# A change to a kernel

A Trainium2 kernel in Tile. Each change is traced through the code before it is run; then its result is given, and at the end why.

## The inputs

From the reference program:

~~~python
D_MODEL = 1024
BATCH = 1
SEQ = 512
DEPTH = 2
DEC_BATCH = 8
DEC_SEQ = 8
PAST_LEN = 2048
PAGE_SIZE = 128
N_A_LAYERS = DEPTH // 2
N_B_LAYERS = DEPTH - N_A_LAYERS
EXPAND = 2
D_INNER = EXPAND * D_MODEL
A_HEAD_K = 128
A_HEADS = D_INNER // A_HEAD_K
A_HEAD_V = D_INNER // A_HEADS
A_CHUNK = 32
B_HEAD_DIM = 64
B_HEADS = D_INNER // B_HEAD_DIM
B_KV_HEADS = B_HEADS // 8
B_GROUP = B_HEADS // B_KV_HEADS
WINDOW = 128
KV_WIDTH = 2 * B_KV_HEADS * B_HEAD_DIM
EPS = 1e-6
F32 = jnp.float32
kernel_name = 'yoco_hgrn2_swa_sink_step'
_drawn_inputs = setup_inputs
def setup_inputs(seed: int = 0) -> dict:
    key = jax.random.key(seed)
    ks = jax.random.split(key, 17)
    nrm = lambda k, shape, s=1.0: s * jax.random.normal(k, shape, F32)
    wb = min(WINDOW, PAST_LEN)
    return {
        'x_prompt': nrm(ks[0], (BATCH, SEQ, D_MODEL)),
        'x_sample': nrm(ks[1], (DEC_BATCH, DEC_SEQ, D_MODEL)),
        'state_hgrn': nrm(ks[2], (N_A_LAYERS, DEC_BATCH, A_HEADS, A_HEAD_K, A_HEAD_V), 0.3),
        'cache_kv_window': nrm(ks[3], (DEC_BATCH, wb, 2, B_KV_HEADS, B_HEAD_DIM)),
        'w_in_a': nrm(ks[4], (N_A_LAYERS, D_MODEL, 4 * D_INNER), D_MODEL ** -0.5),
        'w_out_a': nrm(ks[5], (N_A_LAYERS, D_INNER, D_MODEL), D_INNER ** -0.5),
        'norm_a': 1.0 + nrm(ks[6], (N_A_LAYERS, D_MODEL), 0.02),
        'onorm_a': 1.0 + nrm(ks[7], (N_A_LAYERS, A_HEAD_V), 0.02),
        'lower_bounds_a': 1.0 + nrm(ks[8], (N_A_LAYERS, D_INNER), 0.5),
        'norm_kv': 1.0 + nrm(ks[9], (D_MODEL,), 0.02),
        'w_kv': nrm(ks[10], (D_MODEL, KV_WIDTH), D_MODEL ** -0.5),
        'w_in_b': nrm(ks[11], (N_B_LAYERS, D_MODEL, 2 * D_INNER), D_MODEL ** -0.5),
        'w_out_b': nrm(ks[12], (N_B_LAYERS, D_INNER, D_MODEL), D_INNER ** -0.5),
        'norm_b': 1.0 + nrm(ks[13], (N_B_LAYERS, D_MODEL), 0.02),
        'sinks_b': nrm(ks[14], (N_B_LAYERS, B_HEADS)),
        'norm_f': 1.0 + nrm(ks[15], (D_MODEL,), 0.02),
    }
def setup_inputs(seed=0):
    import zlib
    import numpy as np
    out = dict(_drawn_inputs(seed))
    spreads = {}
    factors = {'state_hgrn': 2.936,
     'onorm_a': 5.14,
     'norm_kv': 2.845,
     'norm_b': 8.0,
     'sinks_b': 7.788,
     'norm_f': 2.846}
    for name, (base, spread) in spreads.items():
        noise = np.random.default_rng([zlib.crc32(name.encode()), seed]).standard_normal(out[name].shape)
        drawn = base * np.exp(spread * noise) if base else spread * noise
        out[name] = jnp.asarray(drawn.astype(out[name].dtype))
    for name, factor in factors.items():
        out[name] = (out[name] * factor).astype(out[name].dtype)
    return out
~~~

## The kernel

This version passes the check below. Parts that the changes do not touch are left out, as marked.

~~~python
import itertools
import math
from contextlib import ExitStack
import concourse.bass as bass
import concourse.tile as tile
from concourse import mybir
from concourse._compat import with_exitstack
from concourse.masks import make_identity
F32 = mybir.dt.float32
F32R = mybir.dt.float32r
I32 = mybir.dt.int32
U8 = mybir.dt.uint8
AF = mybir.ActivationFunctionType
ALU = mybir.AluOpType
PSUM = bass.MemoryType.PSUM
P = 128
D = 1024
KT = D // P
LP = 512
DB = 8
DL = 8
LS = DB * DL
T = LP + LS
HN = T // 2
DI = 2048
NH = 16
NC = LP // P
NHB = 32
HD = 64
NG = 4
EPS = 1e-6
NEG = -1e30
CLAMP = 20.0
SHIFT = 2.0 ** 14
TINY = 2.0 ** -62
LO_DVE = 2
LO_B = 0
LOB = 'b'
OL_POOL = False
EARLY = 100
EARLYB = 100
EARLYI = 400
BOOST = 800
SUM_POOL = (1, 2, 3, 4, 5)
FILL = 2
PSMB = 3
ASK = (3, 4, 5, 6, 7, 8, 10)
VB = 1
EXTRA = 4
LAG = 2
RAW = "d"
SGP = True
WIDE = ()
GAIN = 0
CACHE = 7
W = 192
SILU_POOL = True
SCALE = "vpvp"
PACE = (0.59, 0.59, 0.59, 0.45)
LASTN = 2
SAMPLE = (0, 2, 4, 6, 8, 10, 12)
TAIL = "q6 g6 q7 g7 O4 o6"
ORDER = "g0 q1 g1 q2 g2 q3 O0 g3 q4 g4 q5 O2 g5 " + TAIL
VD = 1
LOWB = 1
GATE_POOL = False
LAG0 = 1
NORM_POOL = (2,)
def view(t, dims, off=0, p0=0, np_=None):
    a = t if isinstance(t, bass.AP) else t[:, :]
    pd = a.ap[0]
    return bass.AP(
        tensor=a.tensor,
        offset=a.offset + p0 * pd[0] + off,
        ap=[[pd[0], pd[1] if np_ is None else np_]] + [list(d) for d in dims],
    )
# ... lines 77 to 102 left out
):
    nc = tc.nc
    act, dve, pool, pe, sp = nc.scalar, nc.vector, nc.gpsimd, nc.tensor, nc.sync
    act.preload_act_table_set("natural_log_exp_and_others")
    cst = ctx.enter_context(tc.tile_pool(name="cst", bufs=1))
    wts = ctx.enter_context(tc.tile_pool(name="wts", bufs=2))
    res = ctx.enter_context(tc.tile_pool(name="res", bufs=1))
    pactx = ctx.enter_context(ExitStack())
    ps = {
        "m": pactx.enter_context(tc.tile_pool(name="psm", bufs=2, space=PSUM)),
        "x": pactx.enter_context(tc.tile_pool(name="psx", bufs=4, space=PSUM)),
    }
    def misc(name):
        return ps["x"].tile([P, 512], F32, tag="x", name=name)
    def main(name):
        return ps["m"].tile([P, 2, 512], F32, tag="m", name=name)
    def half(name):
        return ps["m"].tile([P, 512], F32, tag="m", name=name)
    def early(by=EARLY):
        return tc.high_priority(offset=by)
    ident = cst.tile([P, P], F32, name="ident")
    make_identity(nc, ident)
    ones = cst.tile([P, P], F32, name="ones")
    dve.memset(ones, 1.0)
    eps_c = cst.tile([P, 1], F32, name="eps_c")
    dve.memset(eps_c, EPS)
    stx = ctx.enter_context(ExitStack())
    stp = stx.enter_context(tc.tile_pool(name="start", bufs=1))
    gall = stp.tile([P, D], F32, name="gall")
    xts = []
    def tokens(i, pair=(x_prompt, x_sample)):
        return pair[0][0, i * P : (i + 1) * P, :] if i < 4 else pair[1].rearrange("b t d -> (b t) d")
    for i in range(5):
        n = P if i < 4 else LS
        xt = stp.tile([P, D], F32, name=f"xt{i}")
# ... lines 138 to 141 left out
    vecs = stp.tile([64, P], F32, name="vecs")
# ... lines 143 to 155 left out
    vT = cst.tile([P, 64], F32, name="vT")
    def vec(name, i):
        r, _ = vcol[name]
        return vT[:, r + i : r + i + 1]
    hT = res.tile([P, KT, T], F32, name="hT")
    xhi = res.tile([P, KT, T], F32R, name="xhi")
    xlo = res.tile([P, KT, T], F32R, name="xlo")
    def split_weights(src, name, parts=None):
        n = src.shape[1] * src.shape[2]
        raw = wts.tile([P, 1024], F32, tag="raw", name=f"raw_{name}", bufs=3)
        sp.dma_start(raw[:, :n].rearrange("p (a c) -> p a c", a=src.shape[1]), src)
        hi, lo = parts or [wts.tile([P, 1024], F32R, tag=t, name=f"{t}_{name}") for t in ("whi", "wlo")]
        act.copy(hi[:, :n], raw[:, :n])
        c = n * (LO_B if name[0] in LOB else LO_DVE) // 8
        for eng, r in ((dve, slice(0, c)), (pool, slice(c, n))):
            if r.start < r.stop:
                eng.tensor_tensor(lo[:, r], raw[:, r], hi[:, r].bitcast(F32), ALU.subtract)
        return hi, lo
    def product_cols(pm, whi, wlo, x, c0, c1, width=P, w0=0, nk=KT):
        terms = [(k, w, i) for w, i in ((whi, 0), (whi, 1), (wlo, 0)) for k in range(nk)]
        for n, (k, w, i) in enumerate(terms):
            pe.matmul(
                pm[:, : c1 - c0],
                w[:, k * width + w0 : k * width + w0 + P],
                x(k)[i][:, c0:c1],
                start=n == 0,
                stop=n == len(terms) - 1,
            )
    def product_half(pm, whi, wlo, x, j, width=P, w0=0, nk=KT):
        product_cols(pm, whi, wlo, x, j * HN, (j + 1) * HN, width, w0, nk)
    def product(pm, whi, wlo, xh, xl, width=P, c0=0, nk=KT, order=((0, 1),)):
        for js in order:
            for n, (w, x) in enumerate(((whi, xh), (whi, xl), (wlo, xh))):
                for k in range(nk):
                    for j in js:
                        pe.matmul(
                            pm[:, j, :HN],
                            w[:, k * width + c0 : k * width + c0 + P],
                            x(k, j),
                            start=n == 0 and k == 0,
# ... lines 196 to 199 left out
    def merged(steps, chunks, pace):
        done = due = 0
        for step in steps:
            ask = step if isinstance(step, int) else 0
            due += 0 if isinstance(step, int) else pace[step]
            while done + 1 <= due or done < ask:
                if next(chunks, None) == "wait":
                    assert done >= ask
                    break
                done += 1
        for _ in chunks:
            pass
    def xview(t):
        return lambda k, j: t[:, k, j * HN : (j + 1) * HN]
    def ps2(pm):
        return pm[:, :, :HN]
    def s2(t):
        return t.rearrange("p (j n) -> p j n", j=2)
    ssq = cst.tile([P, 5], F32, name="ssq")
    for i in range(5):
        n = P if i < 4 else LS
        junk = stp.tile([P, D], F32, tag="junk", name=f"junk{i}", bufs=2)
# ... lines 222 to 225 left out
    for i in range(5):
        n = P if i < 4 else LS
        q = ssq[:n, i : i + 1]
        xn = stp.tile([P, D], F32, name=f"xn{i}")
# ... lines 230 to 232 left out
        else:
            dve.scalar_tensor_tensor(xn[:n], xts[i][:n], q, gall[:n], ALU.mult, ALU.mult)
        r = slice(i * P, i * P + n)
        wide = main(f"px{i}") if i in WIDE else None
        for c in range(0, KT, 4):
            px = (wide[:, c // 4, :] if i in WIDE else misc(f"px{i}_{c}")).rearrange("p (k t) -> p k t", k=4)[:, :, :n]
            for k in range(4):
                pe.transpose(px[:, k, :], xn[:n, (c + k) * P : (c + k + 1) * P], ident[:n, :n])
            act.copy(xhi[:, c : c + 4, r], px)
            dve.tensor_tensor(xlo[:, c : c + 4, r], px, xhi[:, c : c + 4, r].bitcast(F32), ALU.subtract)
    def residual(i):
        n = P if i < 4 else LS
        xr = wts.tile([P, 1024], F32, tag="raw", name=f"xr{i}", bufs=3)
        sp.dma_start(xr[:n, :], tokens(i))
        for c in range(2):
            pt = misc(f"pr{i}_{c}").rearrange("p (k t) -> p k t", k=4)[:, :, :n]
            for k in range(4):
                pe.transpose(pt[:, k, :], xr[:n, (4 * c + k) * P : (4 * c + k + 1) * P], ident[:n, :n])
            (act.copy if c else dve.tensor_copy)(hT[:, 4 * c : 4 * c + 4, i * P : i * P + n], pt)
    pv = misc("pv")
    pe.transpose(pv[:, :64], vecs, ident[:64, :64])
    dve.tensor_copy(vT, pv[:, :64])
    r0 = vcol["lb"][0]
    praw = vT[:, r0 : r0 + NH]
    lbt = cst.tile([P, NH], F32, name="lbt")
    lbe = cst.tile([P, NH], F32, name="lbe")
# ... lines 259 to 263 left out
    ln1m = cst.tile([P, NH], F32, name="ln1m")
    lnlb = cst.tile([P, NH], F32, name="lnlb")
    lndf = cst.tile([P, NH], F32, name="lndf")
# ... lines 267 to 270 left out
    act.activation(lnlb, lnlb, AF.Ln)
    dve.tensor_scalar(lbe, lbt, 0.0, -1.0, ALU.is_gt, ALU.add)
    dve.tensor_scalar(lbe, lbe, -NEG, None, ALU.mult)
    dve.tensor_add(lnlb, lnlb, lbe)
    dve.tensor_sub(lndf, ln1m, lnlb)
    si = cst.tile([P, P], I32, name="si")
    ti = cst.tile([P, P], I32, name="ti")
    pool.iota(si, [[0, P]], base=0, channel_multiplier=1)
    pool.iota(ti, [[1, P]], base=0, channel_multiplier=0)
    m_hi = cst.tile([P, P], F32, name="m_hi")
    levels = {hh: cst.tile([P, P], U8, name=f"m{hh}u") for hh in (8, 0)}
    with tc.tile_pool(name="mtp", bufs=1) as mtp:
        xi = mtp.tile([P, P], I32, name="xi")
        xs = mtp.tile([P, P], I32, name="xs")
        dve.tensor_tensor(xi, si, ti, ALU.bitwise_xor)
        gt = mtp.tile([P, P], F32, name="gt")
        ge = mtp.tile([P, P], F32, name="ge")
        dve.tensor_tensor(gt, ti, si, ALU.is_gt)
        dve.tensor_tensor(ge, ti, si, ALU.is_ge)
        ftmp = mtp.tile([P, P], F32, name="ftmp")
        dve.tensor_scalar(m_hi, xi, 16, None, ALU.is_ge)
        dve.tensor_mul(m_hi, m_hi, gt)
        for hh, o in levels.items():
            dve.tensor_scalar(xs, xi, 3, None, ALU.logical_shift_right)
            dve.tensor_scalar(ftmp, xs, 1 if hh else 0, None, ALU.is_equal)
            dve.tensor_mul(o, ftmp, gt if hh else ge)
    bmask = cst.tile([P, 4], F32, name="bmask")
    bi = cst.tile([P, 4], I32, name="bi")
    pool.iota(bi, [[0, 4]], base=0, channel_multiplier=1)
    dve.tensor_scalar(bi, bi, 31, None, ALU.bitwise_and)
    dve.tensor_scalar(bi, bi, 3, None, ALU.logical_shift_right)
    dve.tensor_tensor(bmask, bi, ti[:, :4], ALU.is_equal)
    stx.close()
    def out_product(w_out, k0, ogs):
        nk = len(ogs)
        wd = 256 if nk > 2 else 512
        for mc in range(D // wd):
            src = w_out[0, k0 * P : (k0 + nk) * P, mc * wd : (mc + 1) * wd].rearrange("(k p) c -> p k c", p=P)
            whi, wlo = split_weights(src, f"o{k0}_{mc}")
            for c in range(wd // P):
                m = mc * (wd // P) + c
                pm = main(f"po{k0}_{m}")
                for _ in product(
# ... lines 314 to 318 left out
                    width=wd,
                    c0=c * P,
                    nk=nk,
                ):
# ... lines 323 to 327 left out
    def out_scaled(w_out, k0, ogs, gname, one):
        nk = len(ogs)
        wd = 256 if nk > 2 else 512
        for mc in range(D // wd):
            src = w_out[0, k0 * P : (k0 + nk) * P, mc * wd : (mc + 1) * wd].rearrange("(k p) c -> p k c", p=P)
            whi, wlo = split_weights(src, f"o{k0}_{mc}")
            for c in range(wd // P):
                m = mc * (wd // P) + c
                pm = main(f"po{k0}_{m}")
                for _ in product(
# ... lines 338 to 342 left out
                    width=wd,
                    c0=c * P,
                    nk=nk,
                ):
# ... lines 347 to 360 left out
    def out_last(w_out, k0, ogs, each, between):
# ... lines 362 to 364 left out
        for mc in range(nk):
            src = w_out[0, k0 * P : (k0 + nk) * P, mc * wd : (mc + 1) * wd].rearrange("(k p) c -> p k c", p=P)
            parts = [view(x, [[1, 1024]], off=1024 * mc) for x in (xhi[:, 0, :], xlo[:, 0, :])]
            ws.append(split_weights(src, f"o{k0}_{mc}", parts))
        for j in range(2):
# ... lines 370 to 377 left out
    def add_square(acc, one, j, m):
        r = slice(j * HN, (j + 1) * HN)
        if m == 0:
            act.activation(acc, hT[:, m, r], AF.Square)
        else:
            sq = one(f"nsq{j}_{m}")
            act.activation(sq, hT[:, m, r], AF.Square)
            dve.tensor_add(acc, acc, sq)
    def feature_norm(j):
        rt = rts[j]
        pss = misc(f"ss{j}")
        pe.matmul(pss[:, :HN], ones, rt, start=True, stop=True)
        act.activation(rt, pss[:, :HN], AF.Ln, bias=eps_c, scale=1.0 / D)
        act.activation(rt, rt, AF.Exp, scale=-0.5)
    def scaled(rt, gname, one, j):
        r = slice(j * HN, (j + 1) * HN)
        for k in range(KT):
            u = one(f"u_{gname}{k}_{j}")
            dve.scalar_tensor_tensor(u, hT[:, k, r], vec(gname, k), rt, ALU.mult, ALU.mult)
            act.copy(xhi[:, k, r], u)
            (dve if k % 2 else pool).tensor_tensor(xlo[:, k, r], u, xhi[:, k, r].bitcast(F32), ALU.subtract)
    ci = cache_kv_window.rearrange("b s k g d -> b s (k g d)")
    co = kvw_sample.rearrange("b s k g d -> b s (k g d)")
    rall = res.tile([P, T], F32, name="rall")
    rts = [rall[:, j * HN : (j + 1) * HN] for j in range(2)]
    with ExitStack() as actx:
        wk = actx.enter_context(tc.tile_pool(name="wk", bufs=1))
        ogp = actx.enter_context(tc.tile_pool(name="ogp", bufs=5))
        per = actx.enter_context(tc.tile_pool(name="per", bufs=1))
        rmask = per.tile([P, T], F32, name="rmask")
        dve.memset(rmask, 1.0)
        dve.memset(view(rmask, [[32, 16], [1, 1]]), 0.0)
        dve.memset(view(rmask, [[8, 8], [1, 1]], off=LP), 0.0)
        rmask4 = per.tile([P, 16], F32, name="rmask4")
        dve.memset(rmask4, 1.0)
        dve.memset(view(rmask4, [[4, 4], [1, 1]]), 0.0)
        Xs, Qz, att_s, T64, OFF = [], [], [], [], []
        for i in range(2):
            t = per.tile([P, T], F32, name=f"Xl{i}")
            dve.memset(t, 0.0)
            Xs.append(t)
            t = per.tile([P, DB, 16], F32, name=f"Qz{i}")
            dve.memset(t, 0.0)
            Qz.append(t)
            t = per.tile([LS, P], F32, name=f"atts{i}")
            dve.memset(t, 0.0)
            att_s.append(t)
            t = per.tile([P, NC, 4], F32, name=f"T64{i}")
            dve.memset(t, 0.0)
            T64.append(t)
            OFF.append(per.tile([P, 2, NC, 4], F32, name=f"OFF{i}"))
        def tt(name, tag="t", bufs=5):
            return wk.tile([P, T], F32, tag=tag, name=name, bufs=bufs)
        def log1pexp(ps, name):
            l = tt(f"l{name}")
            act.activation(s2(l), ps2(ps), AF.Abs)
            act.activation(l, l, AF.Exp, scale=-1.0)
            act.activation(l, l, AF.Ln, bias=1.0)
            return l
        def silu_arg(ps, x, name):
            l = tt(f"l{name}")
            act.activation(s2(l), ps2(ps), AF.Abs)
            (act.copy if RAW == "a" else dve.tensor_copy)(s2(x), ps2(ps))
            act.activation(l, l, AF.Exp, scale=-1.0)
            act.activation(l, l, AF.Ln, bias=1.0)
            dve.scalar_tensor_tensor(l, x, 0.0, l, ALU.min, ALU.subtract)
            act.activation(l, l, AF.Exp)
            return l
        def weights_in(h, part):
            c = part * DI + h * P
            return split_weights(w_in_a[0, :, c : c + P].rearrange("(k p) c -> p k c", p=P), f"a{h}_{part}")
        def head_main(h, st):
            KQ = wk.tile([P, 2, T], F32, tag="KQ", name=f"KQ{h}", bufs=2)
            NB = wk.tile([P, 2, T], F32, tag="NB", name=f"NB{h}", bufs=2)
# ... lines 452 to 487 left out
            iT = wk.tile([P, LP + 2 * P], F32, tag="iT", name=f"iT{h}", bufs=1)
# ... lines 489 to 504 left out
            yield
            pvt = misc(f"pvt{h}")
            for c in range(NC):
                pe.transpose(pvt[:, c * P : (c + 1) * P], iT[:, c * P : (c + 1) * P], ident)
            vt = wk.tile([P, NC, P], F32, tag="vt", name=f"vt{h}", bufs=2)
            act.copy(vt.rearrange("p c e -> p (c e)"), pvt)
            pvs = misc(f"pvs{h}")
            for half in range(2):
                pe.transpose(pvs[:, half * P : (half + 1) * P], iT[:, LP + half * P : LP + (half + 1) * P], ident)
            vst = wk.tile([P, 2 * P], F32R, tag="vst", name=f"vst{h}", bufs=1)
            vs = wk.tile([LS, P], F32, tag="vs", name=f"vs{h}", bufs=2)
            act.copy(vst, pvs[:, : 2 * P])
            for half in range(2):
                r = slice(32 * half, 32 * half + 32)
                act.copy(vs[r, :], pvs[r, half * P : (half + 1) * P])
            for r in (slice(32, 64), slice(96, 128)):
                dve.tensor_tensor(vst[r, :], pvs[r, : 2 * P], vst[r, :].bitcast(F32), ALU.subtract)
            vbs = []
            for half in range(2):
                t = wk.tile([P, 4, P], F32R, tag=f"vb{half}", name=f"vb{half}_{h}", bufs=VB)
                pool.tensor_tensor(
                    t,
                    view(vst.bitcast(F32), [[0, 4], [1, P]], off=half * P),
                    view(bmask, [[1, 4], [0, P]]),
                    ALU.mult,
# ... lines 530 to 532 left out
        def lvl(t, h, nblk):
            return view(t.rearrange("p a n -> p (a n)"), [[2 * h, nblk], [T + h, 2], [1, h]])
        def lref(t, h, nblk):
            return view(t.rearrange("p a n -> p (a n)"), [[2 * h, nblk], [T, 2], [0, h]], off=h - 1)
        def flat(t, h, nblk):
            return t[:, : 2 * h * nblk].rearrange("p (n s j) -> p n s j", s=2, j=h)
        def head_rec(h, st, outs):
# ... lines 540 to 542 left out
            b = NB[:, 1, :]
            off, t64 = OFF[i2], T64[i2]
            bend = view(b, [[32, 16], [0, 32]], off=31)
            dve.tensor_sub(
                NB[:, 0, :LP].rearrange("p (n j) -> p n j", j=32), bend, b[:, :LP].rearrange("p (n j) -> p n j", j=32)
            )
            dve.tensor_sub(
                NB[:, 0, LP:].rearrange("p (n j) -> p n j", j=8),
                view(b, [[8, 8], [0, 8]], off=LP + 7),
                b[:, LP:].rearrange("p (n j) -> p n j", j=8),
            )
            B = view(b, [[32, 16]], off=31)
            B4 = view(b, [[P, 4], [32, 4]], off=31)
            I4 = wk.tile([P, 16], F32, tag="I4", name=f"I4{h}", bufs=2)
            dve.tensor_tensor_scan(I4, rmask4, B, 0.0, ALU.mult, ALU.add)
            dve.tensor_sub(
                off[:, 0, :, :], view(I4, [[4, 4], [0, 4]], off=3), I4.rearrange("p (c j) -> p c j", j=4)
            )
            dve.tensor_sub(off[:, 1, :, :], I4.rearrange("p (c j) -> p c j", j=4), B4)
            dve.tensor_copy(
                view(t64.rearrange("p c j -> p (c j)"), [[4, 4], [3, 2]]), view(b, [[P, 4], [32, 2]], off=63)
            )
            G64 = wk.tile([P, LP], F32, tag="G", name=f"G64_{h}", bufs=4)
            for s in range(2):
                dve.tensor_add(
                    view(G64, [[P, 4], [32, 2], [1, 32]], off=64 * s),
                    view(NB[:, s, :], [[P, 4], [32, 2], [1, 32]], off=64 * s),
                    view(t64.rearrange("p c j -> p (c j)"), [[4, 4], [1, 2], [0, 32]], off=2 * s),
                )
            act.activation(G64, G64, AF.Exp)
            dve.tensor_mul(flat(G64, 64, 4), flat(G64, 64, 4), lvl(KQ, 64, 4))
            G32 = wk.tile([P, LP], F32, tag="G", name=f"G32_{h}", bufs=4)
            act.activation(flat(G32, 32, 8), lvl(NB, 32, 8), AF.Exp)
            dve.tensor_mul(flat(G32, 32, 8), flat(G32, 32, 8), lvl(KQ, 32, 8))
            Gs = {64: G64, 32: G32}
            for hh in (16, 8):
                nb = LP // (2 * hh)
                G = wk.tile([P, LP], F32, tag="G", name=f"G{hh}_{h}", bufs=4)
                dve.tensor_sub(flat(G, hh, nb), lvl(NB, hh, nb), lref(NB, hh, nb))
                act.activation(G, G, AF.Exp)
                dve.tensor_mul(flat(G, hh, nb), flat(G, hh, nb), lvl(KQ, hh, nb))
                Gs[hh] = G
            X = Xs[i2]
            KL = wk.tile([P, 2, T], F32, tag="KL", name=f"KL{h}", bufs=1)
            act.activation(KL[:, 0, :], X, AF.Exp, scale=-1.0)
            act.activation(KL[:, 1, :], X, AF.Exp)
            for s, f in ((0, 1.0 / SHIFT), (1, SHIFT)):
                dve.scalar_tensor_tensor(KL[:, s, :], KL[:, s, :], f, KQ[:, s, :], ALU.mult, ALU.mult)
            E = wk.tile([P, 2, T], F32, tag="E", name=f"E{h}", bufs=1)
            for s in range(2):
                dve.tensor_add(
                    E[:, s, :LP].rearrange("p (n j) -> p n j", j=32),
                    NB[:, s, :LP].rearrange("p (n j) -> p n j", j=32),
                    view(off.rearrange("p s c j -> p (s c j)"), [[1, 16], [0, 32]], off=16 * s),
                )
            act.activation(E[:, :, :LP], E[:, :, :LP], AF.Exp)
            act.activation(E[:, :, LP:], NB[:, :, LP:], AF.Exp)
            dec = wk.tile([P, 16], F32, tag="dec", name=f"dec{h}", bufs=2)
            dve.tensor_copy(dec[:, :4], view(E[:, 1, :], [[P, 4]], off=P - 1))
            dve.tensor_copy(dec[:, 4:12], view(E[:, 1, :], [[8, 8]], off=LP + 7))
            KQE = E
            dve.tensor_mul(KQE, KQ, E)
            yield ASK[0]
            att = wk.tile([P, NC, P], F32, tag="att", name=f"att{h}", bufs=1)
            att2 = att.rearrange("p c t -> p (c t)")
            pa = misc(f"pa{h}")
            for c in range(NC):
                c0 = c * P
                G = Gs[16]
                pe.matmul(pa[:, c0 : c0 + P], G[:, c0 : c0 + P], G[:, c0 : c0 + P], start=True, stop=True)
                pe.matmul(
                    pa[0:64, c0 + 64 : c0 + P], G64[:, c0 : c0 + 64], G64[:, c0 + 64 : c0 + P], start=True, stop=True
                )
                for s in range(2):
                    a = c0 + 64 * s
                    pe.matmul(
                        pa[64 * s : 64 * s + 32, a + 32 : a + 64],
                        G32[:, a : a + 32],
                        G32[:, a + 32 : a + 64],
                        start=True,
                        stop=True,
                        tile_position=(0, 64 * s),
                    )
            dve.tensor_tensor(att, pa.rearrange("p (c t) -> p c t", c=NC), view(m_hi, [[0, NC], [1, P]]), ALU.mult)
            for hh in (8, 0):
                pl = misc(f"pl{hh}_{h}")
                for c in range(NC):
                    r = slice(c * P, (c + 1) * P)
                    lt, rt = (Gs[hh], Gs[hh]) if hh else (KL[:, 0, :], KL[:, 1, :])
                    pe.matmul(pl[:, r], lt[:, r], rt[:, r], start=True, stop=True)
                n, o, j = (64 // hh, hh, hh) if hh else (1, 0, P)
                dve.copy_predicated(
                    view(att2, [[P, NC], [2 * hh, n], [1, j]], off=o),
                    view(levels[hh], [[0, NC], [2 * hh, n], [1, j]], off=o),
                    view(pl, [[P, NC], [2 * hh, n], [1, j]], off=o),
                )
            yield ASK[1]
            smg = misc(f"smg{h}")
            pe.matmul(smg[:LS, :LS], KL[:, 0, LP:], KL[:, 1, LP:], start=True, stop=True)
            ats = att_s[i2]
            dve.copy_predicated(
                view(ats, [[32, 4], [1, 16]]),
                view(levels[0][:LS, :], [[16, 4], [1, 16]]),
                view(smg[:LS, :], [[16, 4], [1, 16]]),
            )
            yield ASK[2]
            pkt = misc(f"pkt{h}")
            for c in range(NC):
                pe.transpose(pkt[:, c * P : (c + 1) * P], KQE[:, 0, c * P : (c + 1) * P], ident)
            kt = wk.tile([P, NC, P], F32, tag="kt", name=f"kt{h}", bufs=1)
            act.copy(kt.rearrange("p c e -> p (c e)"), pkt)
            pks = misc(f"pks{h}")
            kd = wk.tile([P, 2 * P], F32, tag="kd", name=f"kd{h}", bufs=1)
            dve.tensor_copy(
                kd.rearrange("p (a q n) -> p a q n", a=2, q=4), view(KQE[:, 0, :], [[32, 2], [0, 4], [1, 32]], off=LP)
            )
            for half in range(2):
                pe.transpose(pks[:, half * P : (half + 1) * P], kd[:, half * P : (half + 1) * P], ident)
            ks = wk.tile([P, 2 * P], F32R, tag="ks", name=f"ks{h}", bufs=1)
            act.copy(ks, pks[:, : 2 * P])
            dve.tensor_tensor(ks[64:, :], pks[64:, : 2 * P], ks[64:, :].bitcast(F32), ALU.subtract)
            yield ASK[3]
            pu = misc(f"pu{h}")
            for c in range(NC):
                pe.matmul(pu[:, c * P : (c + 1) * P], kt[:, c, :], vt[:, c, :], start=True, stop=True)
            Ss = []
            for c in range(NC):
                S = wk.tile([P, P], F32, tag="S", name=f"S{c}_{h}", bufs=4)
# ... lines 671 to 682 left out
            for half in range(2):
                t = wk.tile([P, 4, P], F32, tag="S0", name=f"S0{half}_{h}", bufs=3)
# ... lines 685 to 691 left out
            )
            pso = misc(f"psO{h}")
            pe.matmul(pso[:, :P], ats, vs, start=True, stop=False, skip_group_check=True)
            for bb in range(DB):
                j = bb // 2
                pe.matmul(
# ... lines 698 to 701 left out
                    stop=bb == DB - 1,
                    tile_position=(0, 32 * j),
                    skip_group_check=True,
                )
            po = misc(f"poT{h}")
            for c in range(NC):
                r = slice(c * P, (c + 1) * P)
                pe.matmul(po[:, r], att[:, c, :], vt[:, c, :], start=True, stop=c == 0)
                if c:
                    pe.matmul(po[:, r], KQE[:, 1, r], Ss[c - 1], start=False, stop=True)
            on = wk.tile([P, 5, P], F32, tag="on", name=f"on{h}", bufs=1)
            rs = wk.tile([P, 5], F32, tag="rs", name=f"rs{h}", bufs=2)
            blocks = [pso[:, :P]] + [po[:, c * P : (c + 1) * P] for c in range(NC)]
            for c, o in enumerate(blocks):
                act.activation(on[:, c, :], o, AF.Square, accum_out=rs[:, c : c + 1])
# ... lines 717 to 721 left out
            for half in range(2):
                pus = misc(f"pus{half}_{h}")
                pe.matmul(
                    pus, ks[:, half * P : (half + 1) * P], vbs[half].rearrange("p b e -> p (b e)"), start=True, stop=True
                )
                for q in range(4):
# ... lines 728 to 737 left out
            yield ASK[6]
            pot, pos = misc(f"pot{h}"), misc(f"pos{h}")
            for c in range(NC):
                pe.transpose(pot[:, c * P : (c + 1) * P], on[:, c + 1, :], ident)
            pe.transpose(pos[:, :P], on[:, 0, :], ident)
# ... lines 743 to 752 left out
            oh = ogp.tile([P, T], F32R, tag="oh", name=f"oh{h}")
            ol = ogp.tile([P, T], F32R, tag="ol", name=f"ol{h}")
# ... lines 755 to 757 left out
        def woven(steps, chunks, n):
            done = 0
            for ask in steps:
                while done * 12 < ask * n:
                    next(chunks, None)
                    done += 1
            for _ in chunks:
                pass
        outs = []
        st = {}
        for _ in head_main(0, st):
# ... lines 769 to 785 left out
        out_scaled(w_out_a, NH - 4 + FILL, outs[FILL:], "norm_kv", tt)
        pactx.close()
        ps["m"] = ctx.enter_context(tc.tile_pool(name="psmb", bufs=PSMB, space=PSUM))
        ps["x"] = ctx.enter_context(tc.tile_pool(name="psxb", bufs=8 - PSMB, space=PSUM))
    with ExitStack() as bctx:
        per = bctx.enter_context(tc.tile_pool(name="perb", bufs=1))
        amask = per.tile([P, W], F32, name="amask")
        smask = per.tile([P, 4, 192], F32, name="smask")
        tmpb = tc.tile_pool(name="tmpb", bufs=1)
        tb = tmpb.__enter__()
        jx = tb.tile([P, W], I32, name="jx")
        ix = tb.tile([P, W], I32, name="ix")
        far = tb.tile([P, W], F32, name="far")
# ... lines 799 to 802 left out
        dve.tensor_scalar(ix, ix, P, None, ALU.add)
        dve.tensor_tensor(far, jx, ix, ALU.is_gt)
        dve.tensor_tensor(amask, amask, far, ALU.max)
        dve.tensor_scalar(amask, amask, NEG, None, ALU.mult)
        pi7 = tb.tile([P, P], I32, name="pi7")
        dve.tensor_scalar(pi7, si, 7, None, ALU.bitwise_and)
        dve.tensor_tensor(smask[:, 0, :P], ti, pi7, ALU.is_lt)
        for bp in range(1, 4):
            dve.tensor_copy(smask[:, bp, :P], smask[:, 0, :P])
        c7 = tb.tile([P, LS], I32, name="c7")
        cb = tb.tile([P, LS], I32, name="cb")
        pb6 = tb.tile([P, LS], I32, name="pb6")
        fut = tb.tile([P, LS], F32, name="fut")
        dve.tensor_scalar(c7, ti[:, :LS], 7, None, ALU.bitwise_and)
        dve.tensor_scalar(cb, ti[:, :LS], 3, None, ALU.logical_shift_right)
        dve.tensor_scalar(pb6, si[:, :LS], 6, None, ALU.logical_shift_right)
        dve.tensor_tensor(fut, c7, pi7[:, :LS], ALU.is_gt)
        for bp in range(4):
            o = smask[:, bp, P:]
# ... lines 822 to 827 left out
        snk = per.tile([P, NHB], F32, name="snk")
        sp.dma_start(snk, bass.AP(tensor=sinks_b.tensor, offset=sinks_b.offset, ap=[[0, P], [1, NHB]]))
        snk2 = per.tile([P, NH], F32, name="snk2")
# ... lines 831 to 833 left out
        nsnk2 = per.tile([P, NH], F32, name="nsnk2")
        dve.tensor_scalar(nsnk2, snk2, -1.0, None, ALU.mult)
        snr = per.tile([P, NG], F32, name="snr")
        nsnr = per.tile([P, NG], F32, name="nsnr")
        smk8 = per.tile([P, 8], F32, name="smk8")
        ph8 = per.tile([P, 8], I32, name="ph8")
        dve.tensor_scalar(ph8, si[:, :8], 3, None, ALU.logical_shift_right)
        dve.tensor_scalar(ph8, ph8, 7, None, ALU.bitwise_and)
        dve.tensor_tensor(smk8, ph8, ti[:, :8], ALU.is_equal)
        s8 = per.tile([P, NG, 8], F32, name="s8")
        dve.tensor_tensor(s8, snk.rearrange("p (g h) -> p g h", h=8), view(smk8, [[0, NG], [1, 8]]), ALU.mult)
# ... lines 845 to 847 left out
        def load_cache(c):
            ck = wts.tile([P, 1024], F32, tag="raw", name=f"ck{c}", bufs=3).rearrange("p (b n) -> p b n", b=DB)
            sp.dma_start(ck, ckv[:, :, 0, c * P : (c + 1) * P])
            cv = per.tile([P, DB, P], F32, tag="cv", name=f"cv{c}", bufs=1)
            sp.dma_start(cv, ckv[:, :, 1, c * P : (c + 1) * P])
            kcT = per.tile([P, DB, P], F32, tag="kcT", name=f"kcT{c}", bufs=1)
            for b2 in range(2):
                pt = misc(f"pkc{c}_{b2}")
                for q in range(4):
                    pe.transpose(pt[:, q * P : (q + 1) * P], ck[:, b2 * 4 + q, :], ident)
                act.copy(kcT[:, 4 * b2 : 4 * b2 + 4, :], pt.rearrange("p (b s) -> p b s", b=4))
            return kcT, cv
        caches = [load_cache(0)]
        KDh = per.tile([P, NG, LP], F32R, name="KDh")
        KDl = per.tile([P, NG, LP], F32R, name="KDl")
        Vc = per.tile([P, NC, NG, P], F32R, name="Vc")
        kS = per.tile([P, 2, LS], F32, name="kS")
        vS = per.tile([LS, 256], F32, name="vS")
        def bx(k):
            return xhi[:, k, :], xlo[:, k, :]
        ab = bctx.enter_context(tc.tile_pool(name="ab", bufs=1))
        with tc.tile_pool(name="kvx", bufs=1) as kvx:
            kvo = kvx.tile([P, 512], F32, name="kvo")
            kvs = kvx.tile([LS, 512], F32, name="kvs")
            kvw = [w_kv[:, c * P : (c + 1) * P].rearrange("(k p) c -> p k c", p=P) for c in range(4)]
            kfs = []
            for c0 in range(0, 4, 2):
                ws = [split_weights(kvw[c], f"kv{c}") for c in (c0, c0 + 1)]
                kf = [kvx.tile([P, T], F32, tag=f"kf{c % 2}", name=f"kf{c}", bufs=2) for c in (c0, c0 + 1)]
                for j in range(2):
                    for c in range(2):
                        pm = half(f"pkv{c0 + c}_{j}")
                        product_half(pm, *ws[c], bx, j)
                        if c0 == 0 and c == 0:
                            with tc.high_priority(offset=BOOST):
                                feature_norm(j)
                        dve.tensor_tensor(kf[c][:, j * HN : (j + 1) * HN], pm[:, :HN], rts[j], ALU.mult)
                    if c0:
                        with tc.high_priority(offset=BOOST):
                            scaled(
                                rts[j],
                                "norm_b",
                                lambda n: kvx.tile([P, HN], F32, tag="nu", name=n, bufs=4),
# ... lines 891 to 893 left out
            for c in range(4):
                kf = kfs[c]
                if c < 2:
                    for gi in range(2):
                        g = 2 * c + gi
                        r0 = slice(64 * gi, 64 * gi + 64)
                        for s in range(2):
                            o0 = slice(64 * s, 64 * s + 64)
                            act.copy(KDh[o0, g, :], kf[r0, :LP])
                        same, other = r0, slice(64 - 64 * gi, 128 - 64 * gi)
                        for o0 in (same, other):
                            dve.tensor_tensor(KDl[o0, g, :], kf[r0, :LP], KDh[r0, g, :].bitcast(F32), ALU.subtract)
                    act.copy(kS[:, c, :], kf[:, LP:])
                    pt = misc(f"pkw{c}")
                    pe.transpose(pt[:, :P], kf[:, LP - P : LP], ident)
                    pe.transpose(pt[:LS, P : 2 * P], kf[:, LP:], ident)
                    dve.tensor_copy(kvo[:, c * P : (c + 1) * P], pt[:, :P])
                    dve.tensor_copy(kvs[:, c * P : (c + 1) * P], pt[:LS, P : 2 * P])
                else:
                    g0 = 2 * (c - 2)
                    pt = misc(f"pvw{c}")
                    for n in range(NC):
                        pe.transpose(pt[:, n * P : (n + 1) * P], kf[:, n * P : (n + 1) * P], ident)
                    pt4 = pt.rearrange("p (n g d) -> p n g d", n=NC, g=2)
                    hi = Vc[:, :, g0 : g0 + 2, :64]
                    act.copy(hi, pt4)
                    dve.tensor_tensor(Vc[:, :, g0 : g0 + 2, 64:], pt4, hi.bitcast(F32), ALU.subtract)
                    dve.tensor_copy(kvo[:, c * P : (c + 1) * P], pt[:, 3 * P :])
                    pt2 = misc(f"pvs{c}")
                    pe.transpose(pt2[:LS, :P], kf[:, LP:], ident)
                    dve.tensor_copy(kvs[:, c * P : (c + 1) * P], pt2[:LS, :P])
# ... lines 925 to 928 left out
        ogp = bctx.enter_context(tc.tile_pool(name="ogb", bufs=4))
        def scores(g, pp, n, QS, Ps):
            nm = f"{g}_{pp}_{n}"
            Pt = ab.tile([P, 2, 2, W], F32, tag="P", name=f"P{nm}", bufs=2)
            Ps[n] = Pt
            st = ab.tile([P, 16], F32, tag="st", name=f"st{nm}", bufs=3)
            k0 = [P, 64] if n == 0 else [0, 0]
            for pr in range(2):
                sc = misc(f"sc{nm}_{pr}")[:, : 2 * W].rearrange("p (h s) -> p h s", h=2)
                for hf in range(2):
                    t0 = n * P + 64 * hf
                    ks = slice(t0 - P + k0[hf], t0 + 64)
                    for q, kk in enumerate((KDh, KDl)):
# ... lines 942 to 958 left out
            def by_pairs(t):
                return view(t, [[1, 2], [0, 2]], off=m0)
            def two(t):
                return t.rearrange("p (a b) -> p a b", a=2)
# ... lines 963 to 977 left out
        def turned(g, pp, n, Pt):
# ... lines 979 to 990 left out
            ph = ab.tile([P, 512], F32R, tag="ph", name=f"ph{nm}", bufs=2)
            pl = ab.tile([P, 512], F32R, tag="pl", name=f"pl{nm}", bufs=2)
            act.copy(ph[:, r], pt[:, r])
            dve.tensor_tensor(pl[:, r], pt[:, r], ph[:, r].bitcast(F32), ALU.subtract)
            pk = ab.tile([P, 2, 256], F32R, tag="pk", name=f"pk{nm}", bufs=2)
# ... lines 996 to 1002 left out
        def weighted(g, pp, n, parts, sgt, Vd):
# ... lines 1004 to 1016 left out
            low = ab.tile([64, 512], F32, tag="low", name=f"low{nm}", bufs=LOWB)
            act.copy(low, pav[64:, :])
            o = ab.tile([P, 2, P], F32, tag="ao", name=f"ao{nm}", bufs=LOWB)
# ... lines 1020 to 1026 left out
        def attend_sample(g, heads, Qs, sgS, kcT, cv, gated):
            gr = slice(64 * (g % 2), 64 * (g % 2) + 64)
            po = misc(f"pso{g}")
            def first(bp):
# ... lines 1031 to 1038 left out
                Pt = ab.tile([P, 192], F32, tag="Ps", name=f"P{nm}", bufs=2)
                st = ab.tile([P, 4], F32, tag="sts", name=f"st{nm}", bufs=2)
# ... lines 1041 to 1050 left out
            def second(bp, Pt):
                nm = f"s{g}_{bp}"
                pt = misc(f"pt{nm}")
                pe.transpose(pt[:, :P], Pt[:, :P], ident)
                pe.transpose(pt[:LS, P : 2 * P], Pt[:, P:], ident)
                pT = ab.tile([P, 2, P], F32, tag="pT", name=f"pT{nm}", bufs=2)
                act.copy(pT[:, 0, :], pt[:, :P])
                act.copy(pT[:LS, 1, :], pt[:LS, P : 2 * P])
                return pT
            def third(bp, pT):
                cs = slice(64 * (g % 2), 64 * (g % 2) + 64)
                for e in range(2):
                    bb = 2 * bp + e
                    o = po[:64, bb * 64 : bb * 64 + 64]
                    pe.matmul(o, cv[:, bb, cs], pT[:, 0, 64 * e : 64 * e + 64], start=True, stop=False)
                    pe.matmul(
                        o, vS[:, 64 * g : 64 * g + 64], pT[:LS, 1, 64 * e : 64 * e + 64], start=False, stop=True
                    )
# ... lines 1069 to 1077 left out
            oS = ab.tile([P, 4, LS], F32, tag="oS", name=f"oS{g}", bufs=1)
# ... lines 1079 to 1091 left out
        def sample_part(g, m, oh, ol):
            act.copy(oh[:, LP:], new[g][:, m, :])
            dve.tensor_tensor(ol[:, LP:], new[g][:, m, :], oh[:, LP:].bitcast(F32), ALU.subtract)
        def queries(i, Qs, QS):
# ... lines 1096 to 1098 left out
            for pr in range(2):
                m = 2 * i + pr
                w = split_weights(w_in_b[0, :, m * P : (m + 1) * P].rearrange("(k p) c -> p k c", p=P), f"bq{m}")
                for j in range(2):
# ... lines 1103 to 1106 left out
                    Q = QS[pr][:, 4 * j : 4 * j + 4, :].rearrange("p b (a q) -> p a b q", a=2)
# ... lines 1108 to 1123 left out
        def gates(i, sgS, sgt):
            g, pp = i // 2, i % 2
            for pr in range(2):
# ... lines 1127 to 1129 left out
                for j in range(2):
# ... lines 1131 to 1137 left out
                    if j == 1:
                        silu(sgt[:, pr, :], ab.tile([P, LP], F32, tag="lb", name=f"lb{m}", bufs=1), pool if SILU_POOL else dve)
                        if pp == 1 and pr == 1:
                            silu(sgS, ab.tile([P, 4, LS], F32, tag="oS", name=f"lbs{g}", bufs=1))
# ... lines 1142 to 1157 left out
        def silu(x, l, eng=dve):
            act.activation(l, x, AF.Abs)
            act.activation(l, l, AF.Exp, scale=-1.0)
            act.activation(l, l, AF.Ln, bias=1.0)
            dve.scalar_tensor_tensor(l, x, 0.0, l, ALU.min, ALU.subtract)
            act.activation(l, l, AF.Exp)
            eng.tensor_tensor(x, x, l, ALU.mult)
        def new_group(g):
            Qs = ab.tile([P, DB, 8, DL], F32, tag="Qs", name=f"Qs{g}", bufs=2)
            sgS = ab.tile([P, 4, LS], F32, tag="sgS", name=f"sgS{g}", bufs=2)
            return Qs, sgS
        def twice(g):
            Vd = ab.tile([P, 2, NC, P], F32R, tag="Vd", name=f"Vd{g}", bufs=VD)
            for i in range(2):
                src = Vc[64 * i : 64 * i + 64, :, g, :].bitcast(F32)
                for o in range(2):
                    pool.tensor_copy(Vd[64 * o : 64 * o + 64, i, :, :], src)
            return Vd
        made, spun = [], []
        def attention(i, ends):
            g, pp = i // 2, i % 2
            yield ends["q", i]
            for n in range(NC):
                Ps = {}
                yield from scores(g, pp, n, Qn[i], Ps)
                if n == 2:
                    yield ends["g", i]
                yield from behind()
                made.append((i, n, Ps[n]))
# ... lines 1187 to 1201 left out
        def split_out(i, sgt):
            out = []
            for pr in range(2):
                oh, ol = [ogp.tile([P, T], F32R, tag=t, name=f"{t}b{i}_{pr}") for t in ("oh", "ol")]
                act.copy(oh[:, :LP], sgt[:, pr, :])
                (pool if OL_POOL else dve).tensor_tensor(ol[:, :LP], sgt[:, pr, :], oh[:, :LP].bitcast(F32), ALU.subtract)
                out.append((oh, ol))
                if i % 2:
                    sample_part(i // 2, 2 + pr, oh, ol)
            return out
        def new_queries(i):
            return [
                ab.tile([P, 2 * NC, P], F32R, tag=f"QS{pr}", name=f"QS{i}_{pr}", bufs=2) for pr in range(2)
            ]
# ... lines 1216 to 1231 left out
        def part(kind, i):
# ... lines 1233 to 1237 left out
            elif kind == "g":
                sgts[i] = ab.tile([P, 2, LP], F32, tag="sgt", name=f"sgt{i}", bufs=2)
# ... lines 1240 to 1249 left out
        for _ in part("q", 0):
            pass
        merged(steps(ends), itertools.chain(*[part(*p) for p in order]), dict(zip("swta", PACE)))
        rtok = ab.tile([P, 8], F32, name="rtok")
        tiles = {0: (0, 1), 1: (2, 3, 4)}
        pys = {}
        sql, hgl = [
            per.tile([P, DB, P], F32, tag=t, name=n, bufs=1).rearrange("p a b -> p (a b)")[:, :T]
            for t, n in (("cv", "sql"), ("kcT", "hgl"))
        ]
        def rows(i):
            return slice(i * P, i * P + P) if i < 4 else slice(LP, T)
        def turn(i, k):
            if k % 4 == 0:
                pys[i, k // 4] = half(f"py{i}_{k}") if (i, k) == (4, 4) else misc(f"py{i}_{k}")
            n = P if i < 4 else LS
            src = hgl if k == KT - 1 else hT[:, k, :]
            pe.transpose(pys[i, k // 4][:n, k % 4 * P : (k % 4 + 1) * P], src[:, rows(i)], ident)
        def each(j, m):
# ... lines 1269 to 1273 left out
            else:
                sq = (
                    ab.tile([P, LP], F32, tag="lb", name=f"fsq{j}_{m}", bufs=1)[:, :HN] if m < KT - 1 else sql[:, r]
# ... lines 1277 to 1284 left out
        def finish(j):
# ... lines 1286 to 1297 left out
            for i in tiles[j]:
                n = P if i < 4 else LS
                rc = rtok[:n, i : i + 1]
                yt = (
                    wts.tile([P, D], F32, tag="raw", name=f"yt{i}", bufs=3)
                    if j
                    else ab.tile([P, D], F32, tag="P", name=f"yt{i}", bufs=2)
# ... lines 1305 to 1308 left out
        def between(j, m):
            if j and m == LAG0:
                finish(0)
            if j:
                for k in range(m - LAG, (m if m == KT - 1 else m - LAG) + 1):
                    if k >= 0:
                        for i in tiles[1]:
                            turn(i, k)
            if j and m == KT - 1:
                finish(1)
        out_last(w_out_b, 4 * NG - LASTN, heads[4 * NG - LASTN :], each, between)
_INS = [
# ... lines 1321 to 1337 left out
_OUTS = [
# ... lines 1339 to 1345 left out
def kernel(**inputs):
# ... lines 1347 to 1353 left out
    for name in _INS:
        a = _np.ascontiguousarray(inputs[name])
        arrays[f"in_{name}_dram"] = a
        args.append(nc.dram_tensor(f"in_{name}_dram", a.shape, _mybir.dt.from_np(a.dtype), kind="ExternalInput").ap())
    for i, (shape, dtype) in enumerate(_OUTS):
        dt = _mybir.dt.from_np(_np.dtype(dtype))
        args.append(nc.dram_tensor(f"out_{i}_dram", shape, dt, kind="ExternalOutput").ap())
# ... lines 1361 to 1365 left out
~~~

## The check

Each version is built for the chip and then run in the instruction-level simulator with its race detector on. The run must end, and the outputs must be finite and agree with the reference within bounds. A version can fail by a data race, a semaphore race, a deadlock, NaN or inf, wrong values, a read of memory that it has not written, or a refusal by the build. The simulator fills memory that was never written with NaN and refuses most reads of bytes that still belong to an earlier tile. Tile gives a tile its slot at its first write; tiles of one tag take their slots in the order in which the code first writes them, while other ready work may be reordered; a deadlock over slots is found when the kernel is built.

## Change 1, to the kernel above

~~~diff
--- before.py
+++ after.py
@@ -110,8 +110,10 @@
     pactx = ctx.enter_context(ExitStack())
     ps = {
         "m": pactx.enter_context(tc.tile_pool(name="psm", bufs=2, space=PSUM)),
-        "x": pactx.enter_context(tc.tile_pool(name="psx", bufs=4, space=PSUM)),
+        "x": pactx.enter_context(tc.tile_pool(name="psx", bufs=3, space=PSUM)),
     }
+    pa = pactx.enter_context(tc.tile_pool(name="psa", bufs=1, space=PSUM)).tile([P, NC, P], F32, name="pa")
+    nc.vector.memset(pa, 0.0)
     def misc(name):
         return ps["x"].tile([P, 512], F32, tag="x", name=name)
     def main(name):
@@ -277,23 +279,18 @@
     ti = cst.tile([P, P], I32, name="ti")
     pool.iota(si, [[0, P]], base=0, channel_multiplier=1)
     pool.iota(ti, [[1, P]], base=0, channel_multiplier=0)
-    m_hi = cst.tile([P, P], F32, name="m_hi")
-    levels = {hh: cst.tile([P, P], U8, name=f"m{hh}u") for hh in (8, 0)}
+    m_ge, m_8 = [cst.tile([P, P], U8, name=n) for n in ("m_ge", "m_8")]
     with tc.tile_pool(name="mtp", bufs=1) as mtp:
         xi = mtp.tile([P, P], I32, name="xi")
         xs = mtp.tile([P, P], I32, name="xs")
         dve.tensor_tensor(xi, si, ti, ALU.bitwise_xor)
-        gt = mtp.tile([P, P], F32, name="gt")
         ge = mtp.tile([P, P], F32, name="ge")
-        dve.tensor_tensor(gt, ti, si, ALU.is_gt)
         dve.tensor_tensor(ge, ti, si, ALU.is_ge)
         ftmp = mtp.tile([P, P], F32, name="ftmp")
-        dve.tensor_scalar(m_hi, xi, 16, None, ALU.is_ge)
-        dve.tensor_mul(m_hi, m_hi, gt)
-        for hh, o in levels.items():
-            dve.tensor_scalar(xs, xi, 3, None, ALU.logical_shift_right)
-            dve.tensor_scalar(ftmp, xs, 1 if hh else 0, None, ALU.is_equal)
-            dve.tensor_mul(o, ftmp, gt if hh else ge)
+        dve.tensor_copy(m_ge, ge)
+        dve.tensor_scalar(xs, xi, 3, None, ALU.logical_shift_right)
+        dve.tensor_scalar(ftmp, xs, 0, None, ALU.is_equal)
+        dve.tensor_mul(m_8, ftmp, ge)
     bmask = cst.tile([P, 4], F32, name="bmask")
     bi = cst.tile([P, 4], I32, name="bi")
     pool.iota(bi, [[0, 4]], base=0, channel_multiplier=1)
@@ -426,6 +423,8 @@
             dve.memset(t, 0.0)
             T64.append(t)
             OFF.append(per.tile([P, 2, NC, 4], F32, name=f"OFF{i}"))
+        att = per.tile([P, NC, P], F32, name="att")
+        dve.memset(att, 0.0)
         def tt(name, tag="t", bufs=5):
             return wk.tile([P, T], F32, tag=tag, name=name, bufs=bufs)
         def log1pexp(ps, name):
@@ -603,46 +602,42 @@
             KQE = E
             dve.tensor_mul(KQE, KQ, E)
             yield ASK[0]
-            att = wk.tile([P, NC, P], F32, tag="att", name=f"att{h}", bufs=1)
-            att2 = att.rearrange("p c t -> p (c t)")
-            pa = misc(f"pa{h}")
+            Ks = {64: (G64, G64), 32: (G32, G32), 16: (Gs[16], Gs[16]), 8: (Gs[8], Gs[8])}
+            Ks[0] = KL[:, 0, :], KL[:, 1, :]
+            part = {64: (0, 32, 0, 64), 32: (0, 32, 32, 32), 0: (0, 32, 0, 32), 8: (0, 8, 8, 8), 24: (0, 24, 24, 8)}
+            part[16] = 0, 16, 16, 16
+            turns = "64:0 64:1 32:2 0:3 0:2 24:3 0:1 32:0 8:3 24:2 16:3 0:0 8:2 24:1 16:2 8:1 24:0 16:1 8:0 16:0"
             for c in range(NC):
-                c0 = c * P
-                G = Gs[16]
-                pe.matmul(pa[:, c0 : c0 + P], G[:, c0 : c0 + P], G[:, c0 : c0 + P], start=True, stop=True)
-                pe.matmul(
-                    pa[0:64, c0 + 64 : c0 + P], G64[:, c0 : c0 + 64], G64[:, c0 + 64 : c0 + P], start=True, stop=True
-                )
-                for s in range(2):
-                    a = c0 + 64 * s
+                for x in turns.split():
+                    level, j = [int(v) for v in x.split(":")]
+                    keys, queries = Ks[8 if level == 24 else level]
+                    s0, ns, t0, nt = part[level]
+                    s0, t0 = 32 * j + s0, (64 if level == 64 else 32 * j + t0)
                     pe.matmul(
-                        pa[64 * s : 64 * s + 32, a + 32 : a + 64],
-                        G32[:, a : a + 32],
-                        G32[:, a + 32 : a + 64],
+                        pa[32 * j : 32 * j + ns, c, t0 : t0 + nt],
+                        keys[:, c * P + s0 : c * P + s0 + ns],
+                        queries[:, c * P + t0 : c * P + t0 + nt],
                         start=True,
                         stop=True,
-                        tile_position=(0, 64 * s),
+                        tile_position=(0, 32 * j),
                     )
-            dve.tensor_tensor(att, pa.rearrange("p (c t) -> p c t", c=NC), view(m_hi, [[0, NC], [1, P]]), ALU.mult)
-            for hh in (8, 0):
-                pl = misc(f"pl{hh}_{h}")
-                for c in range(NC):
-                    r = slice(c * P, (c + 1) * P)
-                    lt, rt = (Gs[hh], Gs[hh]) if hh else (KL[:, 0, :], KL[:, 1, :])
-                    pe.matmul(pl[:, r], lt[:, r], rt[:, r], start=True, stop=True)
-                n, o, j = (64 // hh, hh, hh) if hh else (1, 0, P)
-                dve.copy_predicated(
-                    view(att2, [[P, NC], [2 * hh, n], [1, j]], off=o),
-                    view(levels[hh], [[0, NC], [2 * hh, n], [1, j]], off=o),
-                    view(pl, [[P, NC], [2 * hh, n], [1, j]], off=o),
+            smg = misc(f"smg{h}")
+            for j in range(2):
+                r = slice(LP + 32 * j, LP + 32 * j + 32)
+                pe.matmul(
+                    smg[32 * j : 32 * j + 32, :LS],
+                    KL[:, 0, r],
+                    KL[:, 1, LP:],
+                    start=True,
+                    stop=True,
+                    tile_position=(0, 32 * j),
                 )
+            dve.copy_predicated(att, view(m_ge, [[0, NC], [1, P]]), pa)
             yield ASK[1]
-            smg = misc(f"smg{h}")
-            pe.matmul(smg[:LS, :LS], KL[:, 0, LP:], KL[:, 1, LP:], start=True, stop=True)
             ats = att_s[i2]
             dve.copy_predicated(
                 view(ats, [[32, 4], [1, 16]]),
-                view(levels[0][:LS, :], [[16, 4], [1, 16]]),
+                view(m_8[:LS, :], [[16, 4], [1, 16]]),
                 view(smg[:LS, :], [[16, 4], [1, 16]]),
             )
             yield ASK[2]
~~~

### Trace

1. The hunks, in order.
- Hunk 1: `psx` (tag `x`) goes from 4 slots to 3. A new PSUM pool `psa` holds one lasting tile `pa`, `[128, 4, 128]` F32, zeroed by VectorE.
- Hunk 2: `m_hi`, `levels` and `gt` go. The U8 masks `m_ge` and `m_8` come.
- Hunk 3: `att` becomes one lasting tile in `per`, zeroed once.
- Hunk 4: 20 small matmuls per chunk write `pa`, and the `pl` tiles go. `smg` is written in two row halves before `yield ASK[1]`. One `copy_predicated` fills `att`. `ats` uses `m_8`.

2. PSUM space. `psm` holds 2 × `[P, 2, 512]` F32, 4 banks. `psx` takes 3. `pa` is 4 × 128 × 4 = 2048 bytes, 1 bank. The total is 8 of 8 banks, 16384 bytes per partition. `psa` is entered on `pactx`, so `pactx.close()` frees it before `psmb` (3) and `psxb` (5) open.

3. Masks. `ge` is `ti >= si`, column t at or past partition s. `m_ge` is its cast to U8 by a VectorE `tensor_copy`. `m_8` is `(xi >> 3 == 0) * ge`, the formula of the old `levels[0]`. Both are written before `head_rec`. No printed line still names `m_hi`, `levels`, `gt` or `att2`.

4. Are the off-diagonal blocks of a chunk covered with the right factors?
- `64:0`: s0 = 0, ns = 32, t0 = 64, nt = 64: rows 0–31, columns 64–127.
- `64:1`: rows 32–63, the same columns. `G64` holds keys in the first 64 of each 128 and queries in the second, which matches.
- `32:0`: rows 0–31, columns 32–63. `32:2`: s0 = 64, t0 = 96: rows 64–95, columns 96–127. `flat(G32, 32, 8)` puts keys in the first 32 of each 64.
These fill all six 32×32 blocks above the diagonal. For c = 3 the largest operand column is 384 + 127 = 511, inside `LP`.

5. The diagonal block j, in local indices.
- Level 0 writes 0–31 × 0–31 from `KL`, right only inside 8×8 diagonal blocks.
- Level 24 writes rows 0–23, columns 24–31 from `Gs[8]`. That tile has keys in the first 8 of each 16 and queries in the second 8, so rows 16–23 are right and rows 0–15 are not.
- Level 16 writes rows 0–15, columns 16–31 from `Gs[16]`, covering the wrong rows of level 24.
- Level 8 writes rows 0–7, columns 8–15.
What stays of level 0 on or above the diagonal: rows 0–7 × 0–7, 8–15 × 8–15, 16–23 × 16–23, 24–31 × 24–31. These are exactly the four valid blocks.

6. The result needs 0 before 8, 24 and 16, and 24 before 16. Positions in `turns`, counted from 1:
- j = 3: 0 at 4, 24 at 6, 8 at 9, 16 at 11.
- j = 2: 0 at 5, 24 at 10, 8 at 13, 16 at 15.
- j = 1: 0 at 7, 24 at 14, 8 at 16, 16 at 18.
- j = 0: 0 at 12, 24 at 17, 8 at 19, 16 at 20.
All four hold, and 16 + 4 = 20 entries. Overlapping writes to `pa` are write-after-write dependences that Tile tracks. The Trainium skill, "PSUM — Partial Sum Buffer", states that matmuls start and complete in program order, so the later write lands last.

7. Can `start=True` spoil neighbours in the shared bank? The same page states that such a matmul clears the written-bits of its bank and quadrants, not the data, and that unwritten bytes stay readable. Every one of the 80 matmuls per head has `start=True, stop=True`, so each overwrites its own rectangle and none adds. The bits set on idle partitions of an 8-, 16- or 24-row write matter only to a matmul without `start`, and `pa` receives none.

8. Operand legality. Each output starts at partition `32 * j`, equal to the column in `tile_position=(0, 32 * j)`; both SBUF operands start at partition 0 with 128 rows. The Trainium skill, "TensorE: Matmul & The Clock Gate", allows positions 0, 32, 64 and 96 when they match the start partitions. Its quadrant-3 warning concerns the `xbus_sel` table, and it reports a measured 4×4 tiling that uses column 96. The stationary width equals `ns` and the moving width equals `nt`. All writes use row tile 0, so the hazard between row tiles in one bank does not arise.

9. Does `dve.copy_predicated(att, view(m_ge, [[0, NC], [1, P]]), pa)` read unwritten bytes? It reads all of `pa`. No matmul writes the six blocks below the diagonal, such as rows 96–127 × columns 0–95. `nc.vector.memset(pa, 0.0)` wrote them, a 4-byte write that PSUM permits, and `pa` keeps its bank for the whole phase. The three shapes are `[128, 4, 128]`, one input is in PSUM, and the SBUF operands start at partition 0.

10. `att` below the diagonal. The predicate never writes there, and `dve.memset(att, 0.0)` leaves zeros for all 16 heads. On and above the diagonal each head rewrites every element. The leftover level-0 products below the diagonal are selected away, not multiplied, so they cannot reach `att`. The wrong rows of level 24 are overwritten before the read.

11. Ordering across heads. Head h+1 writes `pa` after head h's VectorE read, and writes `att` after head h's `pe.matmul(po[:, r], att[:, c, :], ...)`. Both are dependences on one named tile, for which Tile places the waits. The removed `pl` tiles and the `m_hi` multiply ordered only their own data.

12. `smg`. j = 0 writes rows 0–31 from `KL` columns 512–543; j = 1 writes rows 32–63 from 544–575; both write columns 0–63. The read `view(smg[:LS, :], [[16, 4], [1, 16]])` spans columns 0–63 of rows 0–63, all written.

13. Can three `x` slots deadlock? Tag `x` lost one slot, and `pa` and two `pl` tiles per head left it.
- `smg` is now held across `yield ASK[1]`. With `pvt` and `pvs`, which `head_main` takes before it, at most three are live in all. `pvt` frees at its `act.copy`.
- `pu` is written before `pso` and `po`, three slots at most; its reader builds `Ss` in SBUF.
- `pso` and `po` are live together; a third slot serves the `pus` tiles in turn.
- `pot` and `pos` need two.
- At the start each `px` frees after its copy and subtract.
The last readers of `pu`, `pso`, `po`, `pus`, `pot` and `pos` are left out. The printed lines show no point that needs four at once.

14. Names and SBUF. `part`, `queries`, `keys`, `s0`, `t0` are locals of `head_rec`; `pa` and `att` are no longer assigned there, so they resolve to the outer tiles. `att` moves 2048 bytes from `wk` to `per`, and `m_hi` frees 512, so SBUF use shrinks.

15. Weighing. Coverage, overwrite order, written-bits, banks and first reads all close. The riskiest new access is the whole-tile read of `pa`, closed by `nc.vector.memset(pa, 0.0)` and by the order in `turns`. The remaining exposure is a slot deadlock on three `x` slots in lines left out, then a refusal of the narrow tiled matmuls; no printed line leads to either. The version is expected to pass.

Verdict before the run: it passes the check (chance of passing: 85 in 100).

### Result

The version passed the check. It also gave the right result on a Trainium2 chip.

## Why change 1 passed

A near version read memory that it had not written, or went out of bounds:

~~~text
RuntimeError: Attempt to read data for psum tensor pa0_709 (id: 19) accessed memory that's potentially conflicting with
  - px2_4_169 (line 116, id: 6)
  - px4_4_201 (line 116, id: 10)
~~~

From that version to this one (the hunks that bear on the fault; one other is left out):

~~~diff
--- before.py
+++ after.py
@@ -111,6 +111,8 @@
     ps = {
         "m": pactx.enter_context(tc.tile_pool(name="psm", bufs=2, space=PSUM)),
-        "x": pactx.enter_context(tc.tile_pool(name="psx", bufs=4, space=PSUM)),
+        "x": pactx.enter_context(tc.tile_pool(name="psx", bufs=3, space=PSUM)),
     }
+    pa = pactx.enter_context(tc.tile_pool(name="psa", bufs=1, space=PSUM)).tile([P, NC, P], F32, name="pa")
+    nc.vector.memset(pa, 0.0)
     def misc(name):
         return ps["x"].tile([P, 512], F32, tag="x", name=name)
@@ -606,56 +603,42 @@
             dve.tensor_mul(KQE, KQ, E)
             yield ASK[0]
-            att2 = att.rearrange("p c t -> p (c t)")
-            def strip(out, keys, queries, j, s0, ns, t0, nt):
-                o = slice(32 * j, 32 * j + ns)
+            Ks = {64: (G64, G64), 32: (G32, G32), 16: (Gs[16], Gs[16]), 8: (Gs[8], Gs[8])}
+            Ks[0] = KL[:, 0, :], KL[:, 1, :]
+            part = {64: (0, 32, 0, 64), 32: (0, 32, 32, 32), 0: (0, 32, 0, 32), 8: (0, 8, 8, 8), 24: (0, 24, 24, 8)}
+            part[16] = 0, 16, 16, 16
+            turns = "64:0 64:1 32:2 0:3 0:2 24:3 0:1 32:0 8:3 24:2 16:3 0:0 8:2 24:1 16:2 8:1 24:0 16:1 8:0 16:0"
+            for c in range(NC):
+                for x in turns.split():
+                    level, j = [int(v) for v in x.split(":")]
+                    keys, queries = Ks[8 if level == 24 else level]
+                    s0, ns, t0, nt = part[level]
+                    s0, t0 = 32 * j + s0, (64 if level == 64 else 32 * j + t0)
+                    pe.matmul(
+                        pa[32 * j : 32 * j + ns, c, t0 : t0 + nt],
+                        keys[:, c * P + s0 : c * P + s0 + ns],
+                        queries[:, c * P + t0 : c * P + t0 + nt],
+                        start=True,
+                        stop=True,
+                        tile_position=(0, 32 * j),
+                    )
+            smg = misc(f"smg{h}")
+            for j in range(2):
+                r = slice(LP + 32 * j, LP + 32 * j + 32)
                 pe.matmul(
-                    out[o, t0 : t0 + nt],
-                    keys[:, s0 : s0 + ns],
-                    queries[:, t0 : t0 + nt],
+                    smg[32 * j : 32 * j + 32, :LS],
+                    KL[:, 0, r],
+                    KL[:, 1, LP:],
                     start=True,
                     stop=True,
                     tile_position=(0, 32 * j),
                 )
-            pa = misc(f"pa{h}")
-            G16 = Gs[16]
-            for c in range(NC):
-                c0 = c * P
-                for G, j, s0, ns, t0, nt in (
-                    (G64, 0, 0, 32, 64, 64),
-                    (G64, 1, 32, 32, 64, 64),
-                    (G32, 2, 64, 32, 96, 32),
-                    (G16, 3, 96, 16, 112, 16),
-                    (G32, 0, 0, 32, 32, 32),
-                    (G16, 1, 32, 16, 48, 16),
-                    (G16, 2, 64, 16, 80, 16),
-                    (G16, 0, 0, 16, 16, 16),
-                ):
-                    strip(pa, G, G, j, c0 + s0, ns, c0 + t0, nt)
-            pls = {}
-            for hh, lt, rt in ((8, Gs[8], Gs[8]), (0, KL[:, 0, :], KL[:, 1, :])):
-                pls[hh] = pl = misc(f"pl{hh}_{h}")
-                for n in range(4 * NC):
-                    strip(pl, lt, rt, n % 4, 32 * n, 32, 32 * n, 32)
-            smg = misc(f"smg{h}")
-            for j in range(2):
-                o = slice(32 * j, 32 * j + 32)
-                r = slice(LP + 32 * j, LP + 32 * j + 32)
-                pe.matmul(smg[o, o], KL[:, 0, r], KL[:, 1, r], start=True, stop=True, tile_position=(0, 32 * j))
-            for hh, pl in ((16, pa), (8, pls[8]), (0, pls[0])):
-                n, o, j = (64 // hh, hh, hh) if hh == 8 else (1, 0, P)
-                dve.copy_predicated(
-                    view(att2, [[P, NC], [2 * hh, n], [1, j]], off=o),
-                    view(levels[hh], [[0, NC], [2 * hh, n], [1, j]], off=o),
-                    view(pl, [[P, NC], [2 * hh, n], [1, j]], off=o),
-                )
+            dve.copy_predicated(att, view(m_ge, [[0, NC], [1, P]]), pa)
             yield ASK[1]
             ats = att_s[i2]
-            for j in range(2):
-                r = slice(32 * j, 32 * j + 32)
-                dve.copy_predicated(
-                    view(ats[r, :], [[32, 2], [1, 16]], off=64 * j),
-                    view(levels[0][r, :], [[16, 2], [1, 16]], off=32 * j),
-                    view(smg[r, :], [[16, 2], [1, 16]], off=32 * j),
-                )
+            dve.copy_predicated(
+                view(ats, [[32, 4], [1, 16]]),
+                view(m_8[:LS, :], [[16, 4], [1, 16]]),
+                view(smg[:LS, :], [[16, 4], [1, 16]]),
+            )
             yield ASK[2]
             pkt = misc(f"pkt{h}")
~~~

The place most likely to break is `dve.copy_predicated(att, view(m_ge, [[0, NC], [1, P]]), pa)`. It reads all of `pa`, 2048 bytes per partition. The 20 matmuls per chunk write ten of the sixteen 32×32 blocks, and the six below the diagonal get none. The predicate only selects what reaches `att`; the whole source counts as read. The deciding rule is the simulator's, as the check states it: it refuses most reads of bytes that still belong to an earlier tile.

The near version shows this. It took `pa = misc(f"pa{h}")` from the rotating tag `x`, wrote eight strips per chunk, then read four full 128-column chunks for `hh == 16`. The message names `pa0_709` against `px2_4_169` and `px4_4_201`, start-up transpose tiles of the same tag whose bytes the strips left uncovered.

Here `pa` owns a bank in `psa`, and `nc.vector.memset(pa, 0.0)` writes every byte once. The kernel before the change was protected by its full 128×128 `Gs[16]` matmul per chunk. Values rest on `turns`: in each diagonal block level 0 first and 24 before 16, and the Trainium skill, "PSUM — Partial Sum Buffer", states that matmuls complete in program order. In the near version the mask would likely have discarded the stale bytes on a chip (not run).

The trace in hindsight. Step 9 decided it: the whole-tile read of `pa`, closed by the memset in its own pool, which is the fault the near version met. Steps 4 to 6 recount correctly: six upper blocks, and all sixteen positions in `turns`. 

Step 13 rested partly on left-out lines, the last readers of `pu`, `pso`, `po`, `pus`, `pot` and `pos`, and said so. The pass settles that doubt: three `x` slots built without deadlock. It also settles the acceptance of the 8-, 16- and 24-row matmuls, and the chip run confirms column position 96 from step 8.

To carry over. When a full-tile matmul into PSUM is replaced by partial ones, compare the bytes written with the whole source pattern of the reader, a predicated copy included. Where the check refuses the read, uncovered bytes need an earlier write under the same tile, such as one memset of a lasting tile in its own pool, or a reader narrowed to the written bytes.
